# A change to a kernel

A Trainium2 kernel in raw Bass. Each change is traced through the code before it is run; then its result is given, and at the end why.

## The inputs

From the reference program:

~~~python
D_MODEL = 1024
BATCH = 1
SEQ = 256
DEPTH = 2
N_HEADS = 16
HEAD_DIM = D_MODEL // N_HEADS
D_FF = 4 * D_MODEL
N_A_LAYERS = DEPTH // 2
N_B_LAYERS = DEPTH - N_A_LAYERS
MOBA_BLOCK = 256
MOBA_TOPK = 3
MOBA_Q_CHUNK = 16
FOX_Q_BLOCK = 128
RMS_EPS = 1e-6
NEG_INF = -1e30
DEPTH_2 = 1
EXPAND = 2
D_MIX = EXPAND * D_MODEL
D_SSD = D_MIX // 2
D_MLA = D_MIX - D_SSD
SSD_HEAD_DIM = 64
SSD_HEADS = D_SSD // SSD_HEAD_DIM
SSD_GROUPS = 2
SSD_HPG = SSD_HEADS // SSD_GROUPS
SSD_STATE = 128
CONV_WIDTH = 4
CHUNK = 128
MLA_HEADS = 8
QK_NOPE = 64
QK_ROPE = 32
QK_DIM = QK_NOPE + QK_ROPE
V_HEAD = D_MLA // MLA_HEADS
Q_LORA = 384
KV_LORA = 256
ROPE_THETA = 10000.0
Q_BLOCK = 128
D_FF_2 = 2816
N_MOD = 9
EPS = 1e-6
D_CONV = D_SSD + 2 * SSD_GROUPS * SSD_STATE
IN_WIDTHS = (D_SSD, D_SSD, SSD_GROUPS * SSD_STATE, SSD_GROUPS * SSD_STATE,
             SSD_HEADS, Q_LORA, KV_LORA, QK_ROPE)
D_IN_PROJ = sum(IN_WIDTHS)
IN_SPLITS = tuple(int(v) for v in np.cumsum(IN_WIDTHS)[:-1])
def setup_inputs(seed=0):
    out = dict(first_inputs(seed))
    for name, value in second_inputs(seed + 1).items():
        if name != "x":
            out[name + "_2"] = value
    return out
def setup_inputs(seed=0):
    import zlib
    import numpy as np
    out = dict(_drawn_inputs(seed))
    spreads = {}
    factors = {'attn_norm': 8.0,
     'kv_norm': 8.0,
     'mlp_norm': 3.275,
     'final_norm': 2.708,
     'conv_b_2': 7.442,
     'd_skip_2': 7.442,
     'ssd_norm_w_2': 3.302,
     'q_norm_w_2': 8.0,
     'kv_norm_w_2': 3.142,
     'mla_norm_w_2': 3.257,
     'norm_ffn2_2': 3.438}
    for name, (base, spread) in spreads.items():
        noise = np.random.default_rng([zlib.crc32(name.encode()), seed]).standard_normal(out[name].shape)
        drawn = base * np.exp(spread * noise) if base else spread * noise
        out[name] = __import__('jax').numpy.asarray(drawn.astype(out[name].dtype))
    for name, factor in factors.items():
        out[name] = (out[name] * factor).astype(out[name].dtype)
    return out
~~~

## The kernel

This version passes the check below. Parts that the changes do not touch are left out, as marked.

~~~python
from contextlib import ExitStack
import numpy as np
import concourse.bass as bass
from concourse import mybir
ALU = mybir.AluOpType
ACT = mybir.ActivationFunctionType
AX_X = mybir.AxisListType.X
F32 = mybir.dt.float32
F32R = mybir.dt.float32r
I32 = mybir.dt.int32
U32 = mybir.dt.uint32
P = 128
S = 256
TT = S // P
D = 1024
CT = D // P
H = 16
DH = D // H
# ... lines 19 to 27 left out
NEG = -1e30
EPS = 1e-6
SEG = S + P
# ... lines 31 to 36 left out
U_QK = 0
U_V = U_QK + 2 * D // AW
U_WO0 = U_V + 4
U_MLP0 = U_WO0 + 4
N_MLP = 2 * F1 // AW
U_K = U_MLP0 + N_MLP
U_VS = U_K + D // AW
U_Q = U_VS + 4
# ... lines 45 to 73 left out
COL_A = {n: sum(k for _, k in ROWS_A[:i]) for i, (n, _) in enumerate(ROWS_A)}
# ... lines 75 to 78 left out
ADA_RING = 4
ADA0 = 5
ADA1 = 4
def build(nc, t_in, out):
    g = t_in
    with ExitStack() as ctx:
        def sb(name, shape, dt=F32):
            return ctx.enter_context(nc.sbuf_tensor(name, shape, dt))
        def sem(name):
            return ctx.enter_context(nc.semaphore(name))
# ... lines 89 to 99 left out
        work = sb("work", [P, 6 * SEG])
        stage = sb("stage", [P, 11264])
        gB = sb("gB", [P, D])
        nB = sb("nB", [P, D])
        ident = sb("ident", [P, P])
        identr = sb("identr", [P, P], F32R)
# ... lines 106 to 112 stand in the diff
        wfh = sb("wfh", [P, CT, H], F32R)
        wfl = sb("wfl", [P, CT, H], F32R)
        hb = sb("hb", [P, 4, H])
# ... lines 116 to 126 left out
        rowh = sb("rowh", [P, S], F32R)
        rowl = sb("rowl", [P, S], F32R)
        rowf = sb("rowf", [P, S])
        trig = sb("trig", [P, 4, 2 * TT * 16])
        posi = sb("posi", [P, TT], I32)
        ps = ctx.enter_context(nc.psum_tensor("ps", [P, 8, 512], F32))
        wflat = work[:]
        hr = wflat[:, 0:512]
        hs = wflat[:, 512:1024]
        tb = wflat[:, 0:2 * SEG].rearrange("p (b n) -> p b n", b=2)
# ... lines 137 to 145 stand in the diff
        z = st[:, 0:2048].rearrange("p (t n) -> p t n", t=TT)
        xsT = st[:, 2048:4096].rearrange("p (c n) -> p c n", c=CT)
        xdt = st[:, 2048:4096].rearrange("p (t n) -> p t n", t=TT)
        tail = st[:, 4096:4096 + TT * TAILW].rearrange("p (t n) -> p t n", t=TT)
        xs = st[:, 4096:6144].rearrange("p (t n) -> p t n", t=TT)
        vm = st[:, 6144:8192].rearrange("p (t n) -> p t n", t=TT)
        qtok = st[:, 8192:9728].rearrange("p (t n) -> p t n", t=TT)
        ktok = st[:, 9728:11264].rearrange("p (t n) -> p t n", t=TT)
        qTm = st[:, 8192:10240].rearrange("p (h n) -> p h n", h=HM)
        kTm = [st[:, 10240:11264].rearrange("p (h n) -> p h n", h=4), gB[:].rearrange("p (h n) -> p h n", h=4)]
        cb = st[:, 8192:8192 + 2 * SEG].rearrange("p (g n) -> p g n", g=2)
        sq_scratch = st[:, 9216:11264].rearrange("p (t n) -> p t n", t=TT)
        diag = st[:, 9216:10240].rearrange("p (c n) -> p c n", c=CT)
# ... lines 159 to 170 left out
        w_used = sem("w_used")
# ... lines 172 to 175 left out
        const = sem("const")
# ... lines 177 to 185 left out
        astep = sem("astep")
        pstep = sem("pstep")
# ... lines 188 to 194 stand in the diff
        xn1_done = sem("xn1_done")
        f_ps = sem("f_ps")
        f_copied = sem("f_copied")
        maxed = sem("maxed")
        exped = sem("exped")
        p_tr = sem("p_tr")
        p_copied = sem("p_copied")
        pv_done = sem("pv_done")
# ... lines 203 to 208 left out
        a_landed = [sem(f"a_landed{b}") for b in range(ADA_RING)]
# ... lines 210 to 223 left out
        row_f = sem("row_f")
        crow_hi = sem("crow_hi")
        crow_done = sem("crow_done")
# ... lines 227 to 283 left out
        def bank(b, n=512):
            return ps[:, b, 0:n]
        def banks(b, n):
            return ps[:].rearrange("p b n -> p (b n)")[:, 512 * b:512 * b + n]
        QK_UNITS = [*range(U_QK, U_V), *range(U_K, U_VS), *range(U_Q, U_WO1)]
        TOK_END = [U_WO0, U_Q, U_Z, U_UQ]
        RES_END = [U_MLP0, U_K, U_MLP1, U_FFN1, U_TAIL, U_FFN2, U_END]
        def up_end(n0, i, j, per, body):
            first = n0 + (1 if per == 2 else 2)
            later = n0 + per * j + (0 if per == 2 else 1)
# ... lines 294 to 299 stand in the diff
            if U_UQ <= n < U_XBC:
                return 768 if n == U_UQ + 1 else 2 * 768
# ... lines 302 to 304 left out
        def _(sp):
            for t in range(TT):
                sp.dma_start(x[:, t], g["x"][0, t * P:(t + 1) * P, :]).then_inc(x_landed, 16)
            def load(n, s, src, land=None):
                kn, w = src.shape[1], src.shape[2]
                if not isinstance(n, int) or n >= RING:
                    sp.wait_ge(w_lo, n - RING + 1)
                sp.dma_start(w_view(raw, s, kn, w), src).then_inc(w_landed[s], 16)
            def a_units(n0, w, col0, count):
                for u in range(count):
                    load(n0 + u, slot(n0 + u), w[:, :, col0 + u * AW:col0 + (u + 1) * AW])
            def d_units(n0, w, k0, count, cols):
                for u in range(count):
                    load(n0 + u, slot(n0 + u), w[:, k0 + 2 * u:k0 + 2 * u + 2, cols])
            def mlp(n0, l):
# ... lines 320 to 323 left out
                with sp.Fori(1, (CH1 - 1) // MLP_BODY) as i:
# ... lines 325 to 353 left out
            a_units(U_K, wkv, 0, 4)
            d_units(U_VS, wkv, 0, 4, slice(D, 2 * D))
            a_units(U_Q, foxq, 0, 4)
            d_units(U_WO1, wo[1], 0, 4, slice(0, D))
            mlp(U_MLP1, 1)
            swiglu(U_FFN1, 0)
            d_units(U_TAIL, win, 0, 4, slice(TAIL0, TAIL0 + TAILW))
            d_units(U_Z, win, 0, 4, slice(Z0, Z0 + D))
# ... lines 362 to 366 left out
            d_units(U_OUT, wout, CT, 4, slice(0, D))
            d_units(U_OUT + 4, wout, 0, 4, slice(0, D))
# ... lines 369 to 376 left out
        def _(pool):
            G = nc.gpsimd
            n = [0]
            def link(ins):
                n[0] += 1
                ins.then_inc(pstep, 1)
                pool.wait_ge(pstep, n[0])
            link(G.memset(ident[:], 0.0))
            link(G.memset(cum[:], 1.0))
            link(G.affine_select(out=ident[:], in_=ident[:], compare_op=ALU.not_equal, fill=1.0, base=0,
# ... lines 387 to 400 stand in the diff
            link(G.affine_select(out=work[:, 2 * P:3 * P], in_=work[:, 0:P], compare_op=ALU.is_ge, fill=NEG, base=0,
                                 pattern=[[1, P]], channel_multiplier=-1))
            G.memset(rowh[:].bitcast(F32), 0.0)
            G.memset(rowl[:].bitcast(F32), 0.0)
# ... lines 405 to 420 stand in the diff
            done = [0]
            def split(n, s, size=UNIT):
                act.wait_ge(w_landed[s], landed(n, s))
                if not isinstance(n, int) or n >= RING:
                    act.wait_ge(w_used, used(n))
                A.activation(whi[:, s, 0:size], raw[:, s, 0:size], ACT.Copy).then_inc(w_hi, 1)
# ... lines 427 to 436 left out
            def splits(upto):
                while done[0] <= upto:
                    split(done[0], slot(done[0]), unit_size(done[0]))
                    done[0] += 1
# ... lines 441 to 447 left out
            def gained(stage_name, dst, gain, shift=None, npairs=4, bank_of=TBANK, ntiles=CT):
                for j in range(npairs):
                    act.wait_ge(tr_done, TR0[stage_name] + j + 1)
                    if stage_name == "q":
                        act.wait_ge(in_ready, PAIR0["kv"] + j + 1)
                    n = min(2, ntiles - 2 * j)
                    for q in range(n):
                        c = 2 * j + q
                        src = ps[:, bank_of[j], q * S:(q + 1) * S]
                        if shift is None:
                            ins = A.activation(dst[:, c], src, ACT.Copy, scale=gain(c))
                        else:
                            ins = A.activation(dst[:, c], src, ACT.Identity, scale=gain(c), bias=shift(c))
                    ins.then_inc(in_hi, 1)
            def scale_rows(idx):
                act.wait_ge(r_ready, idx + 1)
                A.activation(xn[:, 1], x[:, 1], ACT.Copy, scale=newt[:, 2, 1:2]).then_inc(xn1_done, 1)
            def gate_copy(k, factor):
                act.wait_ge(gate_ps, k + 1)
                A.activation(gB[:, 0:512], bank(5), ACT.Copy, scale=factor)
                A.activation(gB[:, 512:D], bank(7), ACT.Copy, scale=factor).then_inc(gate_done, 1)
            def plain(h0, j, dst):
# ... lines 470 to 479 stand in the diff
                    act.wait_ge(p_tr, hg - 1)
                b = h % 2
                A.activation(pb[:, b, 0:P], src(b)[:, 0:P], ACT.Exp, bias=nmx[:, b, 0:1], scale=scale,
                             accum_out=rs[:, 0, h:h + 1])
                A.activation(pb[:, b, P:SEG], src(b)[:, P:SEG], ACT.Exp, bias=nmx[:, b, 1:2], scale=scale,
                             accum_out=rs[:, 1, h:h + 1]).then_inc(exped, 1)
            def p_copy(hg, h):
                act.wait_ge(p_tr, hg + 1)
                if h >= 2:
                    act.wait_ge(pv_done, hg - 1)
                A.activation(pt[:, h % 2], bank(2 + h % 2, SEG), ACT.Copy).then_inc(p_copied, 1)
            def heads(h0, count, src, scale):
                for h in range(count):
                    head_exp(h0 + h, h, src, scale)
# ... lines 494 to 502 stand in the diff
                        plain(h0, h // 4 - 1, ah)
                p_copy(h0 + H - 1, H - 1)
                plain(h0, 3, ah)
            def tok_copy(idx, b0, dst):
                act.wait_ge(w_used, TOK_END[idx])
                A.activation(dst, banks(b0, dst.shape[1]), ACT.Copy).then_inc(tok_copied, 1)
            def chunk(cs, used_units, b, silu, buf):
                cs1 = cs + 1
                act.wait_ge(w_used, used_units)
# ... lines 512 to 514 left out
                if silu:
                    A.activation(hr, bank(b), ACT.Silu).then_inc(gated, 1)
                    act.wait_ge(h_sq, cs1)
                    A.activation(hh[:, buf].rearrange("p c n -> p (c n)"), hs, ACT.Copy).then_inc(h_hi, 1)
                else:
                    A.activation(hr, bank(b), ACT.Relu).then_inc(gated, 1)
                    act.wait_ge(gated, cs1)
                    A.activation(hh[:, buf].rearrange("p c n -> p (c n)"), hr, ACT.Square).then_inc(h_hi, 1)
            def mlp(n0, c0):
# ... lines 524 to 530 left out
                with act.Fori(1, (CH1 - 1) // MLP_BODY) as i:
# ... lines 532 to 534 left out
            def swiglu(n0, c0):
# ... lines 536 to 543 left out
                with act.Fori(1, (CH2 - 1) // FFN_BODY) as i:
# ... lines 545 to 549 left out
            for tbl, (names, row0) in enumerate(((ROWS_A, COL_A), (ROWS_B, COL_B))):
                for name, k in names:
                    v = g[name]
                    src = {1: lambda: v.rearrange("(r n) -> r n", n=P),
                           2: lambda: v.rearrange("l (r n) -> (l r) n", n=P),
                           3: lambda: v.rearrange("l j (r n) -> (l j r) n", n=P)}[len(v.shape)]()
                    act.dma_start(rows[row0[name]:row0[name] + k, tbl, :], src).then_inc(rows_landed, 16)
# ... lines 557 to 566 left out
            A.activation(cact[:], vA[:, COL_A["c_2"]:COL_A["c_2"] + CT], ACT.Silu).then_inc(cact_done, 1)
            scale_rows(0)
            gained("attn0", ah, col(vA, COL_A, "attn_norm"))
# ... lines 570 to 581 stand in the diff
            gained("mlp0", ah, col(vA, COL_A, "mlp_norm"))
            mlp(U_MLP0, 0)
            splits(U_K + 1)
# ... lines 585 to 588 left out
            splits(U_K + 2)
            act.wait_ge(sp_in, 1)
            A.activation(sm[:, 2], sm[:, 1], ACT.Exp).then_inc(sp_exp, 1)
# ... lines 592 to 608 stand in the diff
            gained("mlp1", ah, col(vA, COL_A, "mlp_norm", CT))
            mlp(U_MLP1, CHUNK0["mlp1"])
            splits(U_FFN1 + 1)
# ... lines 612 to 624 left out
            act.wait_ge(w_used, TOK_END[2])
            A.activation(tail[:, 0], banks(0, TAILW), ACT.Copy).then_inc(tail_act, 1)
# ... lines 627 to 641 left out
            for t in range(TT):
                act.wait_ge(w_used, TOK_END[3])
# ... lines 644 to 648 left out
            act.wait_ge(w_used, U_UKV)
            A.activation(qtok[:, 0], banks(4, 768), ACT.Copy).then_inc(mq_tok, 1)
            for half in range(2):
                act.wait_ge(w_used, U_UKV + 1 + half)
                src = banks(4 * half, 768).rearrange("p (h n) -> p h n", h=4)
                A.activation(ktok[:, 0].rearrange("p (h n) -> p h n", h=HM)[:, 4 * half:4 * half + 4, 0:NOPE],
                             src[:, :, 0:NOPE], ACT.Copy)
                A.activation(vm[:, 0].rearrange("p (h n) -> p h n", h=HM)[:, 4 * half:4 * half + 4],
                             src[:, :, NOPE:192], ACT.Copy).then_inc(mq_tok, 1)
            splits(U_XBC + 1)
            for u in range(6):
                act.wait_ge(w_used, U_XBC + u + 1)
                if u >= 2:
                    act.wait_ge(conv_out, u - 1)
                for q in range(2):
                    c = 2 * u + q
                    ins = A.activation(conv_buf(u)[:, q], ps[:, u % 3, q * S:(q + 1) * S], ACT.Identity,
                                       scale=conv_w(3, c), bias=vA[:, COL_A["conv_b_2"] + c:COL_A["conv_b_2"] + c + 1])
# ... lines 667 to 669 left out
                dst = xsT[:, 2 * u:2 * u + 2] if u < 4 else bc[:, 2 * (u - 4):2 * (u - 4) + 2]
                A.activation(dst, conv_buf(u), ACT.Silu).then_inc(conv_out, 1)
            splits(U_OUT + 2)
            act.wait_ge(xs_T, 1)
            A.activation(xs[:, 0], banks(4, D), ACT.Copy).then_inc(xs_tok, 1)
# ... lines 675 to 684 left out
            act.wait_ge(row_f, 2)
            A.activation(rowh[0:H], rowf[0:H], ACT.Copy).then_inc(crow_hi, 1)
            act.wait_ge(ac_done, 1)
            for h in range(H):
# ... lines 689 to 693 left out
                A.activation(tb[:, b, S:SEG], ps[:, b, S:SEG], ACT.Exp, bias=nac[:, 1, h:h + 1]).then_inc(dec_exp, 1)
# ... lines 695 to 710 left out
        def _(dve):
# ... lines 712 to 714 left out
            def link(ins):
                n[0] += 1
                ins.then_inc(dstep, 1)
                dve.wait_ge(dstep, n[0])
# ... lines 719 to 725 left out
            def splits(upto):
                while done[0] <= upto:
                    split(done[0], slot(done[0]), unit_size(done[0]))
                    done[0] += 1
            norms = [0]
            def rstd(cols, width, ready=None):
# ... lines 732 to 735 left out
                for step in range(3):
                    link(V.scalar_tensor_tensor(p, y, -0.5, m, ALU.mult, ALU.mult))
                    link(V.tensor_tensor(p, p, y, ALU.mult))
                    ins = V.scalar_tensor_tensor(y, p, 1.5, y, ALU.add, ALU.mult)
# ... lines 740 to 752 left out
            def gained(stage_name, hi, lo, gain, shift=None, npairs=4, bank_of=TBANK, ntiles=CT):
                for j in range(npairs):
                    dve.wait_ge(in_hi, PAIR0[stage_name] + j + 1)
                    for q in range(min(2, ntiles - 2 * j)):
                        c = 2 * j + q
                        src = ps[:, bank_of[j], q * S:(q + 1) * S]
                        if shift is None:
                            ins = V.scalar_tensor_tensor(lo[:, c], src, gain(c), hi[:, c].bitcast(F32),
                                                         ALU.mult, ALU.subtract)
                        else:
                            if j >= 2 and q == 0:
                                dve.wait_ge(in_ready, PAIR0[stage_name] + j - 1)
                            ins = V.tensor_scalar(tmp2[:, j % 2, q * S:(q + 1) * S], src, gain(c), shift(c),
                                                  ALU.mult, ALU.add)
                    if shift is not None:
                        link(ins)
                        ins = V.tensor_tensor(flat(lo[:, 2 * j:2 * j + 2]), tmp2[:, j % 2],
                                              flat(hi[:, 2 * j:2 * j + 2]).bitcast(F32), ALU.subtract)
                    ins.then_inc(in_ready, 1)
            def plain(stage_name, j, hi, lo):
# ... lines 773 to 778 stand in the diff
            def head_max(hg, h, src, scale):
                b = h % 2
                V.reduce_max(mx[:, b, 0:1], src[:, 0:P], AX_X)
                link(V.reduce_max(mx[:, b, 1:2], src[:, P:SEG], AX_X))
                if h >= 2:
                    dve.wait_ge(exped, hg - 1)
                V.tensor_scalar(nmx[:, b], mx[:, b], -scale, None, ALU.mult).then_inc(maxed, 1)
            def o_half(hg, count, half):
                dve.wait_ge(exped, hg)
                hs_ = slice(half * count // 2, (half + 1) * count // 2)
                link(V.reciprocal(rinv[:, :, hs_], rs[:, :, hs_]))
                dve.wait_ge(pv_done, hg)
                w = D // count
                for t in range(TT):
                    V.tensor_tensor(xn[:, t, half * 512:half * 512 + 512].rearrange("p (h n) -> p h n", n=w),
# ... lines 794 to 800 stand in the diff
                    link(V.reciprocal(rinv[:, :, h:h + 1], rs[:, :, h:h + 1]))
                    w = pb[:, h % 2]
                    V.tensor_scalar(w[:, 0:P], w[:, 0:P], rinv[:, 0, h:h + 1], None, ALU.mult)
                    V.tensor_scalar(w[:, P:SEG], w[:, P:SEG], rinv[:, 1, h:h + 1], None,
# ... lines 805 to 820 stand in the diff
                        plain(stage_name, h // 4 - 1, ah, al)
                normalise(H - 1)
                plain(stage_name, 3, ah, al)
            def heads(h0, count, scale):
                for h in range(count):
                    dve.wait_ge(scored, h0 + h + 1)
                    head_max(h0 + h, h, bank(h % 2, SEG), scale)
                    if h == count // 2 + 2:
                        o_half(h0 + count // 2, count, 0)
                o_half(h0 + count, count, 1)
            def residual_wait(idx, t):
                if t == 0:
                    dve.wait_ge(half_done, idx + 1)
                else:
                    dve.wait_ge(w_used, RES_END[idx])
            def residual(idx):
                for t in range(TT):
                    residual_wait(idx, t)
                    V.tensor_tensor(x[:, t], x[:, t], banks(2 * t, D), ALU.add).then_inc(x_ready, 1)
            def gated_residual(idx):
                for t in range(TT):
                    residual_wait(idx, t)
                    link(V.tensor_tensor(xn[:, t], gB[:], banks(2 * t, D), ALU.mult))
                    V.tensor_tensor(x[:, t], x[:, t], xn[:, t], ALU.add).then_inc(x_ready, 1)
            def chunk(cs, b, silu, buf):
# ... lines 846 to 848 left out
                if silu:
                    V.tensor_tensor(hs, hr, bank(b + 1), ALU.mult).then_inc(h_sq, 1)
# ... lines 851 to 889 left out
            def ada_add(b, c):
                dve.wait_ge(a_landed[c % ADA_RING], b * (16 * CT // ADA_RING) + 16 * (c // ADA_RING + 1))
# ... lines 892 to 896 left out
                else:
                    dve.wait_ge(a_sum, b * CT + c)
                    V.scalar_tensor_tensor(aacc, v, cact[:, c:c + 1], aacc, ALU.mult, ALU.add).then_inc(a_sum, 1)
            def ada_out(b0, count):
                w0 = COL_B["b_ada_2"] + CT * b0
                dve.wait_ge(a_red, b0 + count)
                V.tensor_tensor(modT[:].rearrange("p k n -> p (k n)")[:, CT * b0:CT * (b0 + count)],
                                     ps[:, 7, CT * b0:CT * (b0 + count)], vB[:, w0:w0 + CT * count], ALU.add).then_inc(a_out, 1)
                dve.wait_ge(a_out, 1 if b0 == 0 else 2)
            def modulation(k, normw):
                w0 = COL_A[normw]
                V.scalar_tensor_tensor(mgain[:, k], modT[:, k, CT:2 * CT], 1.0, vA[:, w0:w0 + CT],
                                       ALU.add, ALU.mult).then_inc(mod_done, 1)
            def gate_diag(k):
                V.tensor_tensor(diag, ident[:].unsqueeze(1).to_broadcast([P, CT, P]),
                                modT[:, k, 2 * CT:3 * CT].unsqueeze(2).to_broadcast([P, CT, P]),
                                ALU.mult).then_inc(diag_done, 1)
            def gate_copy(k, b0, factor):
                dve.wait_ge(gate_ps, k + 1)
                V.tensor_scalar(gB[:], banks(b0, D), factor, None, ALU.mult).then_inc(gate_done, 1)
            def log1p(k):
                dve.wait_ge(sp_exp, k)
                V.tensor_scalar(sm[:, 3], sm[:, 2], 1.0, None, ALU.add).then_inc(sp_one, 1)
                dve.wait_ge(sp_one, k)
                link(V.scalar_tensor_tensor(sm[:, 1], sm[:, 3], -1.0, sm[:, 2], ALU.add, ALU.subtract))
# ... lines 922 to 925 left out
            def rows_lo(k):
                dve.wait_ge(crow_hi, k)
                V.tensor_tensor(rowl[0:H], rowf[0:H], rowh[0:H].bitcast(F32), ALU.subtract).then_inc(crow_done, 1)
# ... lines 929 to 934 left out
            V.tensor_copy(vA[:], bank(0, NA))
            V.tensor_copy(vB[:], ps[:, 0, P:P + NB]).then_inc(vecs, 1)
            dve.wait_ge(vecs, 1)
            gained("attn0", ah, al, gcol("attn_norm"))
            splits(2)
# ... lines 940 to 951 stand in the diff
            gained("mlp0", ah, al, gcol("mlp_norm"))
            mlp(U_MLP0, 0, 0, ADA0)
            splits(U_K + 1)
# ... lines 955 to 958 left out
            splits(U_K + 2)
            dve.wait_ge(f_ps, 1)
            V.tensor_copy(rowf[0:H], ps[0:H, 3, 0:S]).then_inc(f_copied, 1)
            dve.wait_ge(f_done, 1)
            link(V.tensor_tensor(by_t(sm[:, 0]), by_t(bank(3, TT * H)), hb[:, 0:1].to_broadcast([P, TT, H]), ALU.add))
# ... lines 964 to 977 stand in the diff
            gained("mlp1", ah, al, gcol("mlp_norm", CT))
            mlp(U_MLP1, CHUNK0["mlp1"], ADA0, ADA1)
# ... lines 980 to 1001 left out
            for j in range(16):
                ins = V.memset(trig[:, 3, j:j + 1], float(np.float32(10000.0 ** (-2.0 * j / ROPE))))
# ... lines 1004 to 1009 left out
            two_pi, rnd = 2 * np.pi, 12582912.0
# ... lines 1011 to 1021 left out
            dve.wait_ge(w_used, TOK_END[2])
# ... lines 1023 to 1038 left out
            V.scalar_tensor_tensor(by_t(sm[:, 6]), by_t(sm[:, 5]), -1.0,
                                   aexp[:].unsqueeze(1).to_broadcast([P, TT, H]), ALU.mult, ALU.mult).then_inc(ssd_in, 1)
# ... lines 1041 to 1055 left out
            dve.wait_ge(w_used, U_UKV)
            V.tensor_copy(qtok[:, 1], banks(6, 768)).then_inc(mq_tok2, 1)
            for half in range(2):
                dve.wait_ge(w_used, U_UKV + 1 + half)
                src = banks(4 * half + 2, 768).rearrange("p (h n) -> p h n", h=4)
                V.tensor_copy(kt4[:, 1, 4 * half:4 * half + 4, 0:NOPE], src[:, :, 0:NOPE])
                V.tensor_copy(vm[:, 1].rearrange("p (h n) -> p h n", h=HM)[:, 4 * half:4 * half + 4],
                              src[:, :, NOPE:192]).then_inc(mq_tok2, 1)
# ... lines 1064 to 1094 left out
            for t in range(TT):
                ins = V.tensor_tensor(by_head(xdt[:, t]), by_head(xs[:, t]),
                                      by_t(sm[:, 5])[:, t].unsqueeze(2).to_broadcast([P, H, DH]), ALU.mult)
            ins.then_inc(xdt_done, 1)
            dve.wait_ge(xdt_done, 1)
            for t in range(TT):
                V.tensor_tensor(by_head(xs[:, t]), by_head(xs[:, t]),
                                hb[:, 3].unsqueeze(2).to_broadcast([P, H, DH]), ALU.mult)
# ... lines 1103 to 1113 left out
            dve.wait_ge(cb_ps, 1)
            for gr in range(2):
                V.tensor_copy(cb[:, gr], bank(gr, SEG))
# ... lines 1117 to 1123 stand in the diff
                if h >= 2:
                    dve.wait_ge(y_done, h - 1)
                V.tensor_tensor(pb[:, h % 2], tb[:, h % 2], cb[:, h // CT], ALU.mult).then_inc(dec_m, 1)
            dve.wait_ge(y_done, H)
            dve.wait_ge(z_done, 1)
            for t in range(TT):
                link(V.tensor_tensor(xs[:, t], xs[:, t], banks(4 + 2 * t, D), ALU.add))
# ... lines 1131 to 1154 left out
        def _(pe):
# ... lines 1156 to 1161 left out
            def a_unit(n, s, b, xh, xl, stage_name=None):
                unit_wait(n)
                wh, wl = w_view(whi, s, CT, AW), w_view(wlo, s, CT, AW)
                for m in range(AW // P):
                    o = ps[:, b, m * S:(m + 1) * S]
                    for c in range(CT):
                        if stage_name and m == 0 and c % 2 == 0:
                            pe.wait_ge(in_ready, PAIR0[stage_name] + c // 2 + 1)
# ... lines 1170 to 1173 left out
                ins.then_inc(w_used, 1)
            def last_d_unit(n, s, xh, xl, c0):
                unit_wait(n)
                wh, wl = w_view(whi, s, 2, D), w_view(wlo, s, 2, D)
                for t in range(TT):
# ... lines 1179 to 1184 left out
                    ins.then_inc(half_done if t == 0 else w_used, 1)
            def d_unit(n, s, b0, kn, width, xh, xl, c0, first, last, stage_name=None):
                unit_wait(n)
                wh, wl = w_view(whi, s, kn, width), w_view(wlo, s, kn, width)
                for k in range(kn):
                    c = c0 + k
                    if stage_name and c % 2 == 0:
                        pe.wait_ge(in_ready, PAIR0[stage_name] + c // 2 + 1)
# ... lines 1193 to 1202 left out
                ins.then_inc(w_used, 1)
# ... lines 1204 to 1220 left out
            def heads(h0, count, score, vals, w):
                def weights_T(h):
                    pe.wait_ge(exped, h0 + h + 1)
                    if h >= 2:
                        pe.wait_ge(p_copied, h0 + h - 1)
# ... lines 1226 to 1228 left out
                def values(h):
                    pe.wait_ge(p_copied, h0 + h + 1)
# ... lines 1231 to 1236 left out
                    T.matmul(ps[:, 6 + half, cols], pth[:, S:SEG], v[1], start=False, stop=True).then_inc(pv_done, 1)
                for h in range(2):
                    score(h).then_inc(scored, 1)
                for h in range(count):
                    weights_T(h)
                    if h + 2 < count:
# ... lines 1243 to 1245 left out
                values(count - 1)
            def block_heads(h0, score, bank_free):
                def weights_T(h):
                    pe.wait_ge(p_normed, h0 + h + 1)
                    if h >= 2:
                        pe.wait_ge(p_copied, h0 + h - 1)
                    for k in range(3):
                        ins = T.transpose(ps[:, 2 + h % 2, k * P:(k + 1) * P], pb[:, h % 2, k * P:(k + 1) * P], ident[:])
                    ins.then_inc(p_tr, 1)
                def values(h):
                    pe.wait_ge(p_copied, h0 + h + 1)
                    c, r = h // 2, slice(DH * (h % 2), DH * (h % 2) + DH)
                    o = ps[r, TBANK[c // 2], (c % 2) * S:(c % 2) * S + S]
                    pth, v = pt[:, h % 2], [vt[:, t, h * DH:(h + 1) * DH] for t in range(TT)]
                    T.matmul(o, v[0], pth[:, 0:S], start=True, stop=False)
                    T.matmul(o[:, P:S], v[1], pth[:, S:SEG], start=False, stop=True).then_inc(pv_done, 1)
                for h in range(2):
                    score(h).then_inc(scored, 1)
                for h in range(H):
                    if h + 2 < H:
                        pe.wait_ge(bank_free, h0 + h + 1)
                        score(h + 2).then_inc(scored, 1)
                    weights_T(h)
# ... lines 1269 to 1288 stand in the diff
                T.matmul(o[:, 0:P], qTm[0:QK, h, 0:P], k[:, 0:P], start=True, stop=False)
                T.matmul(o[:, 0:P], identr[:], maskq[:], start=False, stop=True)
                T.matmul(o[:, P:SEG], qTm[0:QK, h, P:S], k, start=True, stop=False)
                return T.matmul(o[:, S:SEG], identr[:], maskq[:], start=False, stop=True)
# ... lines 1293 to 1298 left out
            def gate_rows(k, b):
                pe.wait_ge(diag_done, k + 1)
                for q in range(2):
                    ins = T.matmul(bank(b[q]), cum[:, P:S],
                                   diag[:, 4 * q:4 * q + 4].rearrange("p c n -> p (c n)"), start=True, stop=True)
                ins.then_inc(gate_ps, 1)
            def wo_units(n0, stage_name):
                for u in range(3):
                    d_unit(n0 + u, slot(n0 + u), 0, 2, D, ah, al, 2 * u, u == 0, False, stage_name)
                pe.wait_ge(in_ready, PAIR0[stage_name] + 4)
                last_d_unit(n0 + 3, slot(n0 + 3), ah, al, 6)
            def mlp(n0, c0, stage_name, b0, nb):
# ... lines 1311 to 1314 left out
                def body(i, ada=True):
                    st_ = isinstance(i, int)
                    for j in range(MLP_BODY):
                        u = n0 + 1 + 2 * j + (2 * MLP_BODY * i if st_ else 0)
                        up_(u if st_ else (u, i), slot(u), i * MLP_BODY + (c0 + j + 1), 4 + (j + 1) % MLP_BODY)
                        if j == 0 and ada and not (st_ and i == 0):
                            ada_sum(i + (b0 - 1))
# ... lines 1322 to 1326 left out
                with pe.Fori(1, nb) as i:
# ... lines 1328 to 1330 left out
                if nb == (CH1 - 1) // MLP_BODY:
                    ada_sum(b0 + nb - 1)
                pe.wait_ge(h_ready, c0 + CH1)
                last_d_unit(n0 + N_MLP - 1, slot(n0 + N_MLP - 1), hh[:, 0], hl[:, 0], 0)
            def swiglu(n0, c0, stage_name):
                def pair(u, i, cs, b, name=None):
# ... lines 1337 to 1340 left out
                def body(i):
                    st_ = isinstance(i, int)
                    for j in range(FFN_BODY):
                        u = n0 + 2 + 3 * j
                        pair(u, None if st_ else i, i * FFN_BODY + (c0 + j + 1), 4 + 2 * ((j + 1) % FFN_BODY))
# ... lines 1346 to 1348 left out
                pair(n0, None, c0, 4, stage_name)
                body(0)
                with pe.Fori(1, (CH2 - 1) // FFN_BODY) as i:
# ... lines 1352 to 1354 left out
            pe.wait_ge(const, 1)
            pe.wait_ge(rows_landed, 16 * (len(ROWS_A) + len(ROWS_B)))
            T.transpose(ps[:, 0, 0:NA], rows[0:NA, 0, :], ident[0:NA, 0:NA])
            T.transpose(ps[:, 0, P:P + NB], rows[0:NB, 1, :], ident[0:NB, 0:NB]).then_inc(rows_T, 1)
            norm_T(0)
# ... lines 1360 to 1371 stand in the diff
            norm_T(2, {6: (a_out, 1)})
            pe.wait_ge(wf_done, 1)
# ... lines 1374 to 1378 left out
                T.matmul(o, wfh[:, c], al[:, c], start=False, stop=False)
                ins = T.matmul(o, wfl[:, c], ah[:, c], start=False, stop=(c == CT - 1))
# ... lines 1381 to 1386 stand in the diff
                    for t in range(TT):
                        ins = T.transpose(ps[:, 3, t * H:(t + 1) * H], rowf[0:H, t * P:(t + 1) * P], ident[0:H, 0:H])
# ... lines 1389 to 1392 left out
            T.matmul(ps[0:H, 3, P:S], lf[:, 1], cum[:, 0:P], start=False, stop=True).then_inc(crow_ps, 1)
            pe.wait_ge(in_ready, PAIR0["q"] + 4)
# ... lines 1395 to 1406 stand in the diff
            gate_rows(0, (5, 7))
            norm_T(5, {4: (gate_done, 1)})
# ... lines 1409 to 1439 left out
            for b, src in ((0, ktok), (4, qtok)):
# ... lines 1441 to 1443 left out
                for h in range(HM):
                    for t in range(TT):
                        ins = T.transpose(ps[0:QK, b + h // 2, (h % 2) * S + t * P:(h % 2) * S + (t + 1) * P],
                                          src[:, t, h * QK:(h + 1) * QK], ident[:])
# ... lines 1448 to 1454 left out
            for gr in range(2):
                b_g, c_g = bc[:, gr], bc[:, 2 + gr]
                T.matmul(ps[:, gr, 0:S], b_g[:, 0:P], c_g, start=True, stop=True)
                T.matmul(ps[:, gr, S:SEG], b_g[:, P:S], c_g[:, P:S], start=True, stop=True)
            a = sm[:, 6].rearrange("p (t h) -> p t h", t=TT)
            T.matmul(ps[:, 2, 0:H], cum[:, 0:P], a[:, 0], start=True, stop=True)
            T.matmul(ps[:, 2, H:2 * H], cum[:, P:S], a[:, 0], start=True, stop=False)
# ... lines 1462 to 1468 stand in the diff
            def decay_rows(h):
                if h >= 2:
                    pe.wait_ge(dec_exp, h - 1)
                o = bank(h % 2, SEG)
                sel = identr[:, h:h + 1].to_broadcast([P, P])
                T.matmul(o[:, 0:S], sel, rowh[:], start=True, stop=False)
                T.matmul(o[:, 0:S], sel, rowl[:], start=False, stop=False)
                T.matmul(o[:, 0:P], identr[:], maskt[:], start=False, stop=True)
                T.matmul(o[:, S:SEG], sel, rowh[:, P:S], start=True, stop=False)
                T.matmul(o[:, S:SEG], sel, rowl[:, P:S], start=False, stop=False)
                T.matmul(o[:, S:SEG], identr[:], maskt[:], start=False, stop=True).then_inc(row_ps, 1)
            for h in range(2):
                decay_rows(h)
            for h in range(H):
# ... lines 1483 to 1486 left out
                cols = slice(hc * DH, (hc + 1) * DH)
                m_, v = pb[:, h % 2], [xdt[:, t, h * DH:(h + 1) * DH] for t in range(TT)]
                T.matmul(ps[:, 4 + half, cols], m_[:, 0:P], v[0], start=True, stop=True)
                T.matmul(ps[:, 6 + half, cols], m_[:, P:S], v[0], start=True, stop=False)
                T.matmul(ps[:, 6 + half, cols], m_[:, S:SEG], v[1], start=False, stop=True).then_inc(y_done, 1)
# ... lines 1492 to 1525 left out
~~~

## The check

Each version is built for the chip and then run in the instruction-level simulator with its race detector on. The run must end, and the outputs must be finite and agree with the reference within bounds. A version can fail by a data race, a semaphore race, a deadlock, NaN or inf, wrong values, a read of memory that it has not written, or a refusal by the build. The simulator fills memory that was never written with NaN and refuses most reads of bytes that still belong to an earlier tile. The race detector takes semaphore waits and drains, with what follows from them, as order. Queue order serves between TensorE's matmuls and transposes, except in the row-tile case below; on another engine it does not order a compute instruction's write after an earlier compute instruction's read, whatever the distance. It also counts as data races, when nothing orders them, two engines on one PSUM bank and 32-partition quadrant, reads included; two matmuls from different row tiles of one tiling mode into one bank and quadrant; and two Pool instructions in which different Q7 cores both read or both write the same 16 partitions, the cores being counted from each operand's start partition. A wait on an engine's compute instruction covers its earlier compute instructions. Most reads of SBUF or PSUM bytes last written under another tensor's name are refused, padding included.

## Change 1, to the kernel above

~~~diff
--- before.py
+++ after.py
@@ -106,7 +106,6 @@
         maskq = sb("maskq", [P, P], F32R)
         maskt = sb("maskt", [P, P], F32R)
         cum = sb("cum", [P, S])
-        dist = sb("dist", [P, SEG])
         vA = sb("vA", [P, NA])
         vB = sb("vB", [P, NB])
         wf = sb("wf", [P, CT, H])
@@ -137,9 +136,9 @@
         pb = wflat[:, 2 * SEG:4 * SEG].rearrange("p (b n) -> p b n", b=2)
         pt = wflat[:, 4 * SEG:6 * SEG].rearrange("p (b n) -> p b n", b=2)
         st = stage[:]
-        qT = st[:, 0:2048].rearrange("p (c n) -> p c n", c=CT)
-        kT = st[:, 2048:4096].rearrange("p (c n) -> p c n", c=CT)
+        qx = st[:, 0:4096].rearrange("p (h n) -> p h n", h=H)
         vt = st[:, 4096:6144].rearrange("p (t n) -> p t n", t=TT)
+        kx = st[:, 6144:10240].rearrange("p (h n) -> p h n", h=H)
         aslot = st[:, 6144:6144 + ADA_RING * D].rearrange("p (b n) -> p b n", b=ADA_RING)
         aacc = st[:, 6144 + ADA_RING * D:6144 + (ADA_RING + 1) * D]
         rows = aacc.rearrange("p (j n) -> p j n", j=CT)
@@ -188,7 +187,9 @@
         qk_copied = sem("qk_copied")
         tok_copied = sem("tok_copied")
         scored = sem("scored")
-        biased = sem("biased")
+        krow_done = sem("krow_done")
+        krow_landed = sem("krow_landed")
+        qk_copied2 = sem("qk_copied2")
         p_normed = sem("p_normed")
         half_done = sem("half_done")
         r_ready = sem("r_ready")
@@ -294,6 +295,12 @@
             return (first if j == 0 else later) if isinstance(i, int) else i * (per * body) + later
         def qk_bank(m):
             return 4 + m % 3 if m < 8 else m % 2
+        def qk_half(m, odd):
+            return ps[DH * odd:DH * odd + DH, qk_bank(m)].rearrange("p (c n) -> p c n", c=2)
+        def even_heads(dst, quad):
+            return dst[0:DH, 4 * quad:4 * quad + 3:2]
+        def odd_heads(dst, quad):
+            return dst[0:DH, 4 * quad + 1:4 * quad + 4:2]
         def unit_size(n):
             if U_TAIL <= n < U_Z:
                 return 2 * TAILW
@@ -387,14 +394,6 @@
                                  pattern=[[-1, P]], channel_multiplier=1))
             link(G.affine_select(out=cum[:, 0:P], in_=cum[:, 0:P], compare_op=ALU.is_ge, fill=0.0, base=0,
                                  pattern=[[1, P]], channel_multiplier=-1))
-            link(G.iota(dist[:, 0:P], pattern=[[1, P]], base=0, channel_multiplier=-1,
-                        allow_small_or_imprecise_dtypes=True))
-            link(G.iota(dist[:, P:SEG], pattern=[[1, S]], base=-P, channel_multiplier=-1,
-                        allow_small_or_imprecise_dtypes=True))
-            link(G.affine_select(out=dist[:, 0:P], in_=dist[:, 0:P], compare_op=ALU.is_ge, fill=NEG, base=0,
-                                 pattern=[[-1, P]], channel_multiplier=1))
-            link(G.affine_select(out=dist[:, P:SEG], in_=dist[:, P:SEG], compare_op=ALU.is_ge, fill=NEG, base=P,
-                                 pattern=[[-1, S]], channel_multiplier=1))
             link(G.memset(work[:, 0:P], 0.0))
             link(G.affine_select(out=work[:, P:2 * P], in_=work[:, 0:P], compare_op=ALU.is_ge, fill=NEG, base=0,
                                  pattern=[[-1, P]], channel_multiplier=1))
@@ -405,16 +404,31 @@
             G.tensor_copy(identr[:], ident[:])
             G.tensor_copy(maskq[:], work[:, P:2 * P])
             G.tensor_copy(maskt[:], work[:, 2 * P:3 * P]).then_inc(const, 1)
+            one = slice(DH, DH + 1)
+            pool.wait_ge(const, 1)
+            link(G.memset(qx[one], 1.0))
+            link(G.iota(kx[one], pattern=[[0, H], [1, S]], base=0, channel_multiplier=0,
+                        allow_small_or_imprecise_dtypes=True))
+            for h in range(H):
+                slope = float(np.float32(2.0 ** (-8.0 * (h + 1) / H)))
+                G.tensor_scalar(kx[one, h], kx[one, h], slope * DH ** 0.5, None, ALU.mult).then_inc(krow_done, 1)
             pool.wait_ge(cact_done, 1)
             def fetch(b, c, after):
                 if after is not None:
                     pool.wait_ge(a_sum, after)
                 pool.dma_start(aslot[:, c % ADA_RING], ada[:, c, bass.ds(b * D, D)]).then_inc(a_landed[c % ADA_RING], 16)
-            for c in range(CT):
-                fetch(0, c, None if c < ADA_RING else c - ADA_RING + 1)
-            with pool.Fori(1, ADA0 + ADA1) as b:
+            def fetch_part(b0, count):
                 for c in range(CT):
-                    fetch(b, c, b * CT + (c - ADA_RING + 1))
+                    fetch(b0, c, max(CT * b0 + c - ADA_RING + 1, 0) or None)
+                with pool.Fori(b0 + 1, b0 + count) as b:
+                    for c in range(CT):
+                        fetch(b, c, b * CT + (c - ADA_RING + 1))
+            pool.wait_ge(pv_done, H)
+            fetch_part(0, ADA0)
+            pool.wait_ge(row_f, 1)
+            pool.dma_start(kx[one].rearrange("p h n -> p (h n)"), rowf[0:H]).then_inc(krow_landed, 16)
+            pool.wait_ge(pv_done, 2 * H)
+            fetch_part(ADA0, ADA1)
         @block.scalar
         def _(act):
             A = nc.scalar
@@ -470,10 +484,9 @@
                 act.wait_ge(pv_done, h0 + 4 * (j + 1))
                 A.activation(dst[:, 2 * j:2 * j + 2].rearrange("p c n -> p (c n)"), bank(TBANK[j]),
                              ACT.Copy).then_inc(in_hi, 1)
-            def qk_copy(m, dst, pair):
+            def qk_copy(m, dst, quad):
                 act.wait_ge(w_used, QK_UNITS[m] + 1)
-                A.activation(dst[:, 2 * pair:2 * pair + 2].rearrange("p c n -> p (c n)"), bank(qk_bank(m)),
-                             ACT.Copy).then_inc(qk_copied, 1)
+                A.activation(odd_heads(dst, quad), qk_half(m, 1), ACT.Copy).then_inc(qk_copied, 1)
             def head_exp(hg, h, src, scale):
                 act.wait_ge(maxed, hg + 1)
                 if h >= 2:
@@ -494,9 +507,9 @@
                     if h:
                         p_copy(h0 + h - 1, h - 1)
                 p_copy(h0 + count - 1, count - 1)
-            def block_heads(h0, src):
+            def block_heads(h0):
                 for h in range(H):
-                    head_exp(h0 + h, h, src, DH ** -0.5)
+                    head_exp(h0 + h, h, lambda b: bank(b, SEG), DH ** -0.5)
                     if h:
                         p_copy(h0 + h - 1, h - 1)
                     if h >= 6 and h % 4 == 2:
@@ -570,12 +583,12 @@
             act.wait_ge(small_landed, 16 * (5 + TT))
             A.activation(wfh[:], wf[:], ACT.Copy).then_inc(wf_hi, 1)
             for m in range(8):
-                qk_copy(m, qT if m < 4 else kT, m % 4)
+                qk_copy(m, qx if m < 4 else kx, m % 4)
                 splits(m + 3)
             splits(U_WO0 + 1)
             tok_copy(0, 0, vt[:, 0])
             splits(U_WO0 + 2)
-            block_heads(0, lambda b: tb[:, b])
+            block_heads(0)
             splits(U_MLP0 + 1)
             square(1)
             scale_rows(1)
@@ -592,17 +605,15 @@
             act.wait_ge(sp_one, 1)
             A.activation(sm[:, 4], sm[:, 3], ACT.Ln).then_inc(sp_ln, 1)
             for m in range(4):
-                qk_copy(8 + m, kT, m)
+                qk_copy(8 + m, kx, m)
                 splits(U_K + m + 3)
-            act.wait_ge(row_f, 1)
-            A.activation(rowh[0:H], rowf[0:H], ACT.Copy).then_inc(crow_hi, 1)
             splits(U_Q + 1)
             tok_copy(1, 4, vt[:, 0])
             for m in range(4):
                 splits(U_Q + m + 2)
-                qk_copy(12 + m, qT, m)
+                qk_copy(12 + m, qx, m)
             splits(U_WO1 + 2)
-            block_heads(H, lambda b: bank(b, SEG))
+            block_heads(H)
             splits(U_MLP1 + 1)
             square(3)
             scale_rows(3)
@@ -773,6 +784,9 @@
                 dve.wait_ge(in_hi, PAIR0[stage_name] + j + 1)
                 V.tensor_tensor(flat(lo[:, 2 * j:2 * j + 2]), bank(TBANK[j]),
                                 flat(hi[:, 2 * j:2 * j + 2]).bitcast(F32), ALU.subtract).then_inc(in_ready, 1)
+            def qk_copy(m, dst, quad):
+                dve.wait_ge(w_used, QK_UNITS[m] + 1)
+                V.tensor_copy(even_heads(dst, quad), qk_half(m, 0)).then_inc(qk_copied2, 1)
             def tok_copy(idx, b0, dst):
                 dve.wait_ge(w_used, TOK_END[idx])
                 V.tensor_copy(dst, banks(b0 + 2, dst.shape[1])).then_inc(tok_copied2, 1)
@@ -794,7 +808,7 @@
                                     bank(4 + 2 * t + half).rearrange("p (h n) -> p h n", n=w),
                                     rinv[:, t, hs_].unsqueeze(2).to_broadcast([P, count // 2, w]),
                                     ALU.mult).then_inc(o_ready, 1)
-            def block_heads(h0, biased_head, stage_name):
+            def block_heads(h0, stage_name):
                 scale = DH ** -0.5
                 def normalise(h):
                     dve.wait_ge(exped, h0 + h + 1)
@@ -805,16 +819,7 @@
                                     ALU.mult).then_inc(p_normed, 1)
                 for h in range(H):
                     dve.wait_ge(scored, h0 + h + 1)
-                    if biased_head:
-                        if h >= 2:
-                            dve.wait_ge(exped, h0 + h - 1)
-                        slope = float(np.float32(2.0 ** (-8.0 * (h + 1) / H)))
-                        V.scalar_tensor_tensor(tb[:, h % 2], dist[:], slope / scale, bank(h % 2, SEG),
-                                               ALU.mult, ALU.add).then_inc(biased, 1)
-                        dve.wait_ge(biased, h + 1)
-                        head_max(h0 + h, h, tb[:, h % 2], scale)
-                    else:
-                        head_max(h0 + h, h, bank(h % 2, SEG), scale)
+                    head_max(h0 + h, h, bank(h % 2, SEG), scale)
                     if h:
                         normalise(h - 1)
                     if h >= 7 and h % 4 == 3:
@@ -940,12 +945,13 @@
             dve.wait_ge(wf_hi, 1)
             V.tensor_tensor(wfl[:], wf[:], wfh[:].bitcast(F32), ALU.subtract).then_inc(wf_done, 1)
             for m in range(8):
+                qk_copy(m, qx if m < 4 else kx, m % 4)
                 splits(m + 3)
             splits(U_WO0 + 1)
             tok_copy(0, 0, vt[:, 1])
             splits(U_WO0 + 2)
             dve.wait_ge(const, 1)
-            block_heads(0, True, "o0")
+            block_heads(0, "o0")
             splits(U_MLP0 + 1)
             residual(0)
             norm(1)
@@ -964,14 +970,18 @@
             V.scalar_tensor_tensor(sm[:, 1], sm[:, 0], -1.0, sm[:, 0], ALU.mult, ALU.min).then_inc(sp_in, 1)
             log1p(1)
             V.scalar_tensor_tensor(sm[:, 5], sm[:, 0], 0.0, sm[:, 4], ALU.min, ALU.subtract).then_inc(lf_done, 1)
-            splits(U_K + 6)
+            for m in range(4):
+                qk_copy(8 + m, kx, m)
+                splits(U_K + m + 3)
             dve.wait_ge(crow_ps, 1)
             V.tensor_scalar(rowf[0:H], ps[0:H, 3, 0:S], -(DH ** 0.5), None, ALU.mult).then_inc(row_f, 1)
-            rows_lo(1)
             splits(U_Q + 1)
             tok_copy(1, 4, vt[:, 1])
+            for m in range(4):
+                splits(U_Q + m + 2)
+                qk_copy(12 + m, qx, m)
             splits(U_WO1 + 2)
-            block_heads(H, False, "o1")
+            block_heads(H, "o1")
             splits(U_MLP1 + 1)
             residual(2)
             norm(3)
@@ -1117,7 +1127,7 @@
             V.tensor_scalar(sm[:, 7], bank(2, TT * H), -1.0, None, ALU.mult).then_inc(ac_done, 1)
             V.tensor_copy(rowf[0:H], ps[0:H, 3, 0:S]).then_inc(row_f, 1)
             gate_diag(1)
-            rows_lo(2)
+            rows_lo(1)
             gate_copy(1, 2, 1.0)
             for h in range(H):
                 dve.wait_ge(dec_exp, h + 1)
@@ -1269,20 +1279,13 @@
                     if h:
                         values(h - 1)
                 values(H - 1)
-            def pair_score(h, rows):
-                c, r = h // 2, slice(64 * (h % 2), 64 * (h % 2) + 64)
+            def pair_score(h):
                 o = bank(h % 2, SEG)
-                ins = T.matmul(o[:, 0:P], qT[r, c, 0:P], kT[r, c, 0:P], start=True, stop=not rows)
-                if rows:
-                    mask_and_row(o, 0, h)
-                ins = T.matmul(o[:, P:SEG], qT[r, c, P:S], kT[r, c, :], start=True, stop=not rows)
-                return mask_and_row(o, 1, h) if rows else ins
-            def mask_and_row(o, t, h):
-                lo, hi = (0, P) if t == 0 else (P, SEG)
-                sel = identr[:, h:h + 1].to_broadcast([P, P])
-                T.matmul(o[:, hi - P:hi], identr[:], maskq[:], start=False, stop=False)
-                T.matmul(o[:, lo:hi], sel, rowh[:, 0:hi - lo], start=False, stop=False)
-                return T.matmul(o[:, lo:hi], sel, rowl[:, 0:hi - lo], start=False, stop=True)
+                q, k = qx[0:DH + 1, h], kx[0:DH + 1, h]
+                T.matmul(o[:, 0:P], q[:, 0:P], k[:, 0:P], start=True, stop=False)
+                T.matmul(o[:, 0:P], identr[:], maskq[:], start=False, stop=True)
+                T.matmul(o[:, P:SEG], q[:, P:S], k, start=True, stop=False)
+                return T.matmul(o[:, S:SEG], identr[:], maskq[:], start=False, stop=True)
             def mla_score(h):
                 o = bank(h % 2, SEG)
                 k = kTm[h // 4][0:QK, h % 4]
@@ -1360,12 +1363,15 @@
             for m in range(8):
                 if m >= 3:
                     pe.wait_ge(qk_copied, m - 2)
+                    pe.wait_ge(qk_copied2, m - 2)
                 a_unit(U_QK + m, slot(U_QK + m), qk_bank(m), ah, al, "attn0" if m == 0 else None)
             d_units(U_V, 4, 0, ah, al)
             pe.wait_ge(qk_copied, 8)
+            pe.wait_ge(qk_copied2, 8)
             pe.wait_ge(tok_copied, 1)
             pe.wait_ge(tok_copied2, 1)
-            block_heads(0, lambda h: pair_score(h, False), biased)
+            pe.wait_ge(krow_done, H)
+            block_heads(0, pair_score, exped)
             wo_units(U_WO0, "o0")
             norm_T(1)
             mlp(U_MLP0, 0, "mlp0", 0, ADA0)
@@ -1381,6 +1387,7 @@
             ins.then_inc(f_ps, 1)
             for m in range(8, 12):
                 pe.wait_ge(qk_copied, m - 1)
+                pe.wait_ge(qk_copied2, m - 1)
                 a_unit(U_K + m - 8, slot(U_K + m - 8), qk_bank(m), ah, al)
                 if m == 8:
                     pe.wait_ge(f_copied, 1)
@@ -1395,12 +1402,14 @@
             d_units(U_VS, 4, 4, ah, al)
             for m in range(12, 16):
                 pe.wait_ge(qk_copied, m - 1)
+                pe.wait_ge(qk_copied2, m - 1)
                 a_unit(U_Q + m - 12, slot(U_Q + m - 12), qk_bank(m), bh, bl)
             pe.wait_ge(qk_copied, 16)
+            pe.wait_ge(qk_copied2, 16)
             pe.wait_ge(tok_copied, 2)
             pe.wait_ge(tok_copied2, 2)
-            pe.wait_ge(crow_done, 1)
-            block_heads(H, lambda h: pair_score(h, True), exped)
+            pe.wait_ge(krow_landed, 16)
+            block_heads(H, pair_score, exped)
             wo_units(U_WO1, "o1")
             norm_T(3)
             mlp(U_MLP1, CHUNK0["mlp1"], "mlp1", ADA0, ADA1)
@@ -1462,7 +1471,7 @@
             T.matmul(ps[:, 2, H:2 * H], cum[:, 0:P], a[:, 1], start=False, stop=True)
             T.matmul(ps[0:H, 3, 0:S], a[:, 0], cum[:], start=True, stop=False)
             T.matmul(ps[0:H, 3, P:S], a[:, 1], cum[:, 0:P], start=False, stop=True).then_inc(cb_ps, 1)
-            pe.wait_ge(crow_done, 2)
+            pe.wait_ge(crow_done, 1)
             gate_rows(1, (2, 3))
             pe.wait_ge(in_ready, PAIR0["mla"] + 4)
             pe.wait_ge(xdt_done, 1)
~~~

### Trace

1. Hunks in order.
- 106: `dist` removed.
- 137: `qT`, `kT` replaced by `qx` = st[0:4096] and `kx` = st[6144:10240], each [P, 16, 256]. `kx` overlays `aslot` exactly. `rows`/`aacc` is st[10240:11264].
- 188: `biased` out; `krow_done`, `krow_landed`, `qk_copied2` in.
- 294: `qk_half`, `even_heads`, `odd_heads`.
- 387: Pool iota/selects on `dist` removed.
- 405: Pool fills partition 64 of `qx` and `kx`; ada fetches split, gated by `pv_done`; DMA `rowf` to `kx[one]`.
- 470 to 605: ScalarE copies odd heads from PSUM partitions 64:128; exp reads the bank; first `crow_hi` removed.
- 773 to 1117: VectorE copies even heads; bias step removed; first `rows_lo` removed, second renumbered.
- 1269 to 1462: `pair_score` with K=65 plus mask; new PE waits; `crow_done` 2 becomes 1.

2. Copy shapes and PSUM quadrants. `even_heads(dst, 0)` is `0:3:2`, heads 0 and 2; `odd_heads` is `1:4:2`, heads 1 and 3; quad 3 gives 12, 14 and 13, 15. The source is [64, 2, 256] and chunk c of the bank holds heads 2c (partitions 0:64) and 2c+1 (64:128), so the mapping holds. Do the two copies collide on one bank? VectorE reads quadrants 0 and 1, ScalarE quadrants 2 and 3. The Trainium skill, "PSUM — Partial Sum Buffer", states that different quadrants of one bank run clean. ScalarE reads from partition 64 and writes from partition 0; whether the builder restricts that shift, the Trainium skill does not say.

3. Bank reuse for QK units. m=0..7 use banks 4,5,6,4,5,6,4,5; PE at m=3 waits `qk_copied` and `qk_copied2` ≥ 1, at m=7 ≥ 5 (m=4's copy, bank 5). For m≥8, bank m%2 and wait ≥ m−1 covers copy m−2. `d_units(U_VS, 4, 4, ...)` uses banks 4 to 7, disjoint from 0 and 1. Closed by the added waits.

4. Progress of the VectorE stream. `qk_copy(m)` waits `w_used` ≥ unit+1; earlier `splits(2)` and `splits(m+2)` have supplied unit m. For K, `splits(U_K + 2)` precedes copy 8 and unit 9 is already split. For Q, `splits(U_Q + m + 2)` precedes each copy, as on ScalarE. No cycle arises. Pool waits `pv_done` ≥ 16, which needs only `krow_done` from Pool, given earlier. `row_f` 1 comes after the first ada part, so the Pool order matches.

5. Counts. `krow_done`: 16 increments, PE waits 16. `crow_hi`: now only the increment after `row_f` ≥ 2; `rows_lo(1)` waits 1; `crow_done` reaches 1, PE waits 1. `row_f` keeps two increments. `fetch_part(0, 5)`: c=0..3 give `max(≤0, 0) or None` = None, c=4 gives 1, c=7 gives 4, as before. `fetch_part(5, 4)`: c=0 waits `a_sum` ≥ 37, same formula as the old loop. The counts agree.

6. Pool writes to row 64. `pool.wait_ge(const, 1)`, then memset and iota are linked. The 16 `tensor_scalar` write disjoint column ranges `kx[one, h]`, all starting at partition 64 for input and output, so the same core by start partition. They follow the linked iota. Row 64 is disjoint from the copies on rows 0:64. Whether `qx` bytes are touched earlier under lines left out cannot be seen; `rows` lies beyond 10240.

7. `aslot` over `kx`. First fetch waits `pv_done` ≥ 16, a PE increment after all layer-0 scores; those scores followed `qk_copied` 8 and `krow_done` 16. Then copies 8..11 write `kx[0:64]` over `aslot`. VectorE's `ada_add` reads precede them; the copies wait `w_used` for U_K units, which PE issues after `ada_sum` (waits left out) and `norm_T(2, {6: (a_out, 1)})`. `a_out` follows `a_red`, so the chain plausibly covers `a_sum` 40; the body of `ada_sum` is not printed. The DMA to `kx[one]` waits `row_f` ≥ 1, a VectorE increment after all `ada_add` of part one. The second part waits `pv_done` ≥ 32, after `krow_landed`. The next write of `rowf` (line 1128) lies far downstream of PE's `krow_landed` wait. In layer 1, `qx` row 64 still holds 1.0, since `z` and `xsT` come later.

8. The row DMA. Destination is [1, 4096] on partition 64, source `rowf[0:H]` is [16, 256]; element counts match and both last dims are contiguous, same dtype. How the builder pairs these patterns is not printed.

9. PE row tiles, the question the K=65 change raises. Before, odd heads ran at row 64 and even at row 0. Now q and k start at partition 0 with 65 rows, and the mask matmul with 128 rows, all from partition 0. `mla_score` has the same form with `0:QK`. All start at row 0, so no two row tiles meet in one bank. `values` is unchanged.

10. Accumulation bits in `pair_score`. Matmul 1 `start=True` clears the bank and writes 0:128; the mask adds onto 0:128; matmul 3 `start=True` clears bits, data in 0:128 stays, writes 128:384; the mask adds on 256:384. Correct by the `has_written` rule of the same PSUM page.

11. Bank 0/1 readers in layer 0. VectorE `reduce_max` reads bank h%2 after `scored`; ScalarE exp reads after `maxed`, which follows the linked reduces. PE's `score(h + 2)` now waits `exped` ≥ h+1, covering both readers. Does VectorE's max for head h+2 overlap the exp of head h? It waits `scored` ≥ h+3, which follows `exped` ≥ h+1. Removed wait `exped ≥ h0+h−1` guarded `tb` only; `head_max` keeps its own for `nmx`. The first scores into banks 0 and 1 follow `tok_copied`, `tok_copied2` and, in layer 1, `qk_copied*` 16.

12. Values. Old bias: `dist` = j − p for tile 0 and j − 128 − p for tile 1 (key minus query), times slope/scale = slope·8, masked above the diagonal. New bias: slope·8·j, differing by a per-row constant that the max subtraction removes. Largest term is 0.707·8·255 ≈ 1443 in fp32, harmless. Masks: old select kept p − j ≥ 0; `maskq` has the same pattern; for tile 1, 128 + p − j ≥ 0 equals the mask on the last 128 keys. Layer 1: old added `rowh + rowl` per key for head h; new adds `rowf[h]` through kx[64, h]. Equal.

13. Removed ScalarE wait `row_f ≥ 1`. It preceded `tok_copy(1, 4, ...)`, which has its own `w_used` wait, and `w_used` at U_Q follows `crow_ps`. The removed `rowh` write leaves the memset as prior writer. PE's later use of bank 3 for transposes against VectorE's read for `row_f`: covered through `krow_landed`, which follows `row_f`.

14. `work` against Pool: `tb` no longer used in layer 0; `pb` writes follow `const` by the chain through `krow_done`.

15. Weighing. No printed line yields a fault. The riskiest new access is the ScalarE write to `kx` over `aslot` in layer 1, closed through `w_used` after `norm_T(2, {6: (a_out, 1)})`; next come the single-partition DMA and the partition-shifted copy, which depend on the builder. The forecast is a pass.

Verdict before the run: it passes the check (chance of passing: 66 in 100).

### Result

The version passed the check. It also gave the right result on a Trainium2 chip.

## Why change 1 passed

A near version failed with a data race:

~~~text
RaceCondition: Serialization hazard (Pool instruction with Q7 core 4 writing SBUF partitions 64-79 then Pool instruction with Q7 core 0 writing SBUF partitions 64-79): the earlier instruction is Pool instruction #17 and engine Pool is only synchronized with Pool instructions through #12 when the current instruction issues; two Q7 cores both reading, or both writing, the same 16 SBUF partitions at the same time can corrupt data and hang the Pool engine (seen on trn2 hardware). Make the Pool engine wait for the earlier instruction's completion before it issues the current one.
Earlier instruction:
[cut]
~~~

From that version to this one:

~~~diff
--- before.py
+++ after.py
@@ -406,11 +406,11 @@
             G.tensor_copy(maskt[:], work[:, 2 * P:3 * P]).then_inc(const, 1)
             one = slice(DH, DH + 1)
-            G.memset(qx[one], 1.0)
+            pool.wait_ge(const, 1)
+            link(G.memset(qx[one], 1.0))
             link(G.iota(kx[one], pattern=[[0, H], [1, S]], base=0, channel_multiplier=0,
                         allow_small_or_imprecise_dtypes=True))
             for h in range(H):
                 slope = float(np.float32(2.0 ** (-8.0 * (h + 1) / H)))
-                ins = G.tensor_scalar(kx[one, h], kx[one, h], slope * DH ** 0.5, None, ALU.mult)
-            ins.then_inc(krow_done, 1)
+                G.tensor_scalar(kx[one, h], kx[one, h], slope * DH ** 0.5, None, ALU.mult).then_inc(krow_done, 1)
             pool.wait_ge(cact_done, 1)
             def fetch(b, c, after):
@@ -1371,5 +1371,5 @@
             pe.wait_ge(tok_copied, 1)
             pe.wait_ge(tok_copied2, 1)
-            pe.wait_ge(krow_done, 1)
+            pe.wait_ge(krow_done, H)
             block_heads(0, pair_score, exped)
             wo_units(U_WO0, "o0")
~~~

The tightest spot is the first Pool write to partition 64. The deciding rule comes from the check's description and the message: two Pool instructions race if, when nothing orders them, different Q7 cores write the same 16 partitions, with cores counted from the operand's start partition.

Five unlinked full-height instructions precede that write: the `rowh` and `rowl` memsets and the copies into `identr`, `maskq` and `maskt`. In these, core 4 writes partitions 64-79. `G.memset(qx[one], 1.0)` starts at partition 64, so it counts as core 0 on the same partitions.

The near version issued it with no wait. The message reports synchronisation through #12 and an earlier instruction #17, a gap of five, so the pair is likely the `maskt` copy and this memset. `pool.wait_ge(const, 1)` closes it: the `maskt` copy increments `const`, and the wait covers the four before it. In the original kernel the five shared one core mapping and only DMA issue followed.

On trn2 this has been seen to corrupt data and hang the engine, as the message says; the near version was not run on a chip.

The added `link` on the memset and the per-head `krow_done` increments are likely not the cure, since all these operands start at partition 64. Each alone is not run.

The trace in hindsight. Step 6 decided it: it quotes `pool.wait_ge(const, 1)` but does not say which hazard the wait closes, and applies the core rule only among the `tensor_scalar` instructions. Step 15 therefore named `kx` over `aslot` as the riskiest access and omitted the memset.

Step 4 is false in "needs only `krow_done` from Pool": PE also waits on `const`, which Pool increments earlier, so no cycle follows.

Steps 6 and 7 rested on left-out lines, among them the body of `ada_sum`. Steps 2 and 8 rested on unknown builder behaviour. The result settles these: the partition-shifted ScalarE copy and the [16, 256] to [1, 4096] DMA built and gave right values on the chip, and the simulator reported no race on `aslot`.

To carry over. When a change adds a Pool instruction whose operand starts at a different partition from the Pool instructions before it, count the Q7 cores from each start partition. Check that a wait on the last unlinked instruction comes before the new one, even when the tensors differ.
